# A change to a kernel

A Trainium2 kernel in raw Bass. Each change is traced through the code before it is run; then its result is given, and at the end why.

## The inputs

From the reference program:

~~~python
D_MODEL = 1024
BATCH = 1
SEQ = 512
DEPTH = 1
D_MIX = D_MODEL
EPS = 1e-6
ROPE_THETA = 10000.0
MLA_HEADS = 8
MLA_QK_NOPE = 64
MLA_QK_ROPE = 32
MLA_QK_DIM = MLA_QK_NOPE + MLA_QK_ROPE
MLA_V_DIM = 64
MLA_Q_RANK = 256
MLA_KV_RANK = 128
MLA_WIDTH = MLA_HEADS * MLA_V_DIM
ATTN_BLOCK = 128
RET_HEADS = 8
RET_HEAD_DIM = 64
RET_WIDTH = RET_HEADS * RET_HEAD_DIM
RET_CHUNK = 128
IN_SPLITS = (
    MLA_Q_RANK,
    MLA_KV_RANK,
    MLA_QK_ROPE,
    RET_WIDTH, RET_WIDTH, RET_WIDTH, RET_WIDTH,
)
IN_COLS = sum(IN_SPLITS)
PEER_HEADS = 8
PEER_N_KEYS = 128
PEER_N_EXPERTS = PEER_N_KEYS * PEER_N_KEYS
PEER_KEY_DIM = 256
PEER_HALF = PEER_KEY_DIM // 2
PEER_TOPK = 16
PEER_TOKEN_BLOCK = 128
DEPTH_2 = 2
N_MIXERS = 4
NORM_EPS = 1e-6
HEAD_DIM = 64
NEG_INF = -1e30
POOL_WINDOWS = (2, 4, 8, 16)
POOL_GROUP = D_MODEL // len(POOL_WINDOWS)
DIFF_HEADS = D_MODEL // (2 * HEAD_DIM)
DIFF_SUBLN_EPS = 1e-5
Q_BLOCK = 128
LRU_WIDTH = D_MODEL
LRU_BLOCKS = D_MODEL // HEAD_DIM
def setup_inputs(seed=0):
    out = dict(first_inputs(seed))
    for name, value in second_inputs(seed + 1).items():
        if name != "x":
            out[name + "_2"] = value
    return out
def setup_inputs(seed=0):
    import zlib
    import numpy as np
    out = dict(_drawn_inputs(seed))
    spreads = {}
    factors = {'g_q_norm': 8.0,
     'g_kv_norm': 3.652,
     'g_ret_norm': 11.146,
     'diff_lam_q1_2': 3.364,
     'ffn_conv_b_2': 4.471,
     'g_norm2': 4.142,
     'diff_lam_k2_2': 2.808}
    for name, (base, spread) in spreads.items():
        noise = np.random.default_rng([zlib.crc32(name.encode()), seed]).standard_normal(out[name].shape)
        drawn = base * np.exp(spread * noise) if base else spread * noise
        out[name] = jnp.asarray(drawn.astype(out[name].dtype))
    for name, factor in factors.items():
        out[name] = (out[name] * factor).astype(out[name].dtype)
    return out
~~~

## The kernel

This version passes the check below. Parts that the changes do not touch are left out, as marked.

~~~python
from contextlib import ExitStack
import numpy as np
import concourse.bass as bass
from concourse import mybir
F32 = mybir.dt.float32
F32R = mybir.dt.float32r
I32 = mybir.dt.int32
U32 = mybir.dt.uint32
ACT = mybir.ActivationFunctionType
ALU = mybir.AluOpType
AX = mybir.AxisListType.X
P = 128
D, T = 1024, 512
KT, TT = D // P, T // P
EPS = 1e-6
ROPE_THETA = 10000.0
MLA_H, NOPE, ROPE, MLA_V, Q_RANK = 8, 64, 32, 64, 256
MLA_QK = NOPE + ROPE
RET_H, RET_D = 8, 64
PEER_H, PEER_KEYS, TOPK = 8, 128, 16
N_EXP = PEER_KEYS * PEER_KEYS
DIFF_H, HD = 8, 64
SUBLN_EPS = 1e-5
LAM_INIT = float(0.8 - 0.6 * np.exp(-0.3))
D_FF = 2816
FT = D_FF // P
# ... lines 27 to 30 left out
CHUNK, STAGES, SLOTS = 2048, 2, 4
C_LAT, C_KV, C_RQK, C_RG, C_RV = 0, 1, 2, 6, 8
C_UQ, C_UKV, C_OUT, C_QUERY, C_PEER = 10, 11, 12, 16, 24
# ... lines 34 to 36 left out
C_QKV = C_FFN1 + 2 * FT
C_WO = C_QKV + 12
# ... lines 39 to 47 left out
ONES, IDENT, SWAP64, SWAP96, BLOCKMEAN, CAUSAL, IOTA = range(7)
NTAB = 7
TB = 32
SP = 128
TD = T - SP
SLOT_GROUPS = P // SP
ROUNDS = PEER_H * TOPK // SLOT_GROUPS
# ... lines 55 to 70 left out
def build(nc, A, O):
    out = O.get("out")
    with ExitStack() as ctx:
# ... lines 74 to 79 left out
        xT = sb("xT", [P, KT, T])
        hH = sb("hH", [P, KT, T], F32R)
        hL = sb("hL", [P, KT, T], F32R)
        stage = [sb(f"stage{i}", [P, CHUNK]) for i in range(STAGES)]
        wH = [sb(f"wH{i}", [P, CHUNK], F32R) for i in range(SLOTS)]
        wL = [sb(f"wL{i}", [P, CHUNK], F32R) for i in range(SLOTS)]
        vec = sb("vec", [P, NVEC])
        tab = sb("tab", [P, NTAB, P])
        mod = sb("mod", [P, 48])
        gain1 = sb("gain1", [P, KT])
        gain2 = sb("gain2", [P, KT])
        small = sb("small", [P, 16])
        scr = sb("scr", [P, 9, T])
# ... lines 93 to 98 left out
        sc = small[:, 8:8 + KT]
        ps = ctx.enter_context(nc.psum_tensor("ps", [P, 8, T], F32))
        def col(name, i=0, n=1):
            o, m = VEC[name]
            assert i + n <= m
            return vec[:, o + i:o + i + n]
        with ExitStack() as s1:
            ada = [sb(f"ada{i}", [P, CHUNK], scope=s1) for i in range(4)]
            ada_sum1 = sb("ada_sum1", [P, CHUNK], scope=s1)
# ... lines 108 to 163 left out
        PAD = 8
# ... lines 165 to 182 left out
        ld_const = sem("ld_const")
        ld_x = sem("ld_x")
        ld_ada = [sem(f"ld_ada{i}") for i in range(4)]
# ... lines 186 to 189 left out
        s_ada = sems("ada", "silu", "exp", "summed", "cols", "mod")
        s_norm = sems("norm", "diag", "spread", "sq", "sum", "rec", "root", "xr", "t", "hi", "lo")
        NORMS = (("norm1", KT, 1), ("normq", 2, 1), ("normkv", 1, 1), ("norm2", KT, 1), ("final1", KT, 0),
# ... lines 193 to 199 stand in the diff
            for t in range(TT):
                m = pe.matmul(ps[:, bank + t, 0:weights.shape[1]], sq[:, t * P:(t + 1) * P], weights, start=first,
                              stop=last)
            return m
        FOLDED = ("ffn0", "mix1", "ffn1")
        def norm_out(k):
            return scr[:, (7, 8, 0, 1)[k % 4], :]
        def norm_bank(name):
            return 3 if name in ("mix1", "ffn1") else 0 if name in ("final1", "final2") else 7
        def n_at(name, what):
            at = 0
            for n, tiles, split in NORMS:
                if n == name:
                    return at
                if n == "mix0" and what in ("sq", "sum"):
                    continue
                if what in ("rec", "root"):
                    at += 1
# ... lines 218 to 224 stand in the diff
        s_turn = sems("turn", "proj", "copied", "perm", "roped")
        s_rp = sems("rproj", "proj", "gate", "value")
        s_rt = sems("ret", "scores", "decayed", "y", "ycopied", "ld0", "ld1", "ld2", "ld3")
        s_rn = sems("retn", "mean", "cent", "sq", "var", "rec", "root", "scaled", "spread", "gexp", "gated", "yn", "hi", "lo")
        s_mr = sems("mrope", "proj", "copied", "perm", "roped", "kr")
        s_mk = sems("mkv", "k", "kcopied", "v", "vcopied")
        s_ma = sems("mla", "scores", "negmax", "exp", "probs", "trans", "pt", "o", "hi", "lo")
        s_wo = sems("wout", "proj", "added")
        s_q = sems("query", "keys", "proj", "copied", "scores", "scopied", "top", "negbest", "gexp", "chosen",
# ... lines 234 to 241 left out
        s_f = sems("ffn", "proj", "conv", "gelu", "act", "hi", "lo", "o", "added")
# ... lines 243 to 249 left out
        def load(sp, c, src, c0=None):
            k = c if c0 is None else c0
            n = src.shape[-1]
            if k >= STAGES:
                sp.wait_ge(w_split, c - (STAGES - 1))
            sp.dma_start(stage[k % STAGES][:, 0:n], src).then_inc(ld_stage[k % STAGES], 16)
# ... lines 256 to 280 left out
        def split_hi_at(act, k):
            if k < C_END:
                split_hi(act, k, chunk_len(k))
        def split_lo_at(dve, k):
            if k < C_END:
                split_lo(dve, k, chunk_len(k))
        def three(pe, dst, lh, ll, rh, rl, first, last, begins=False):
            m = pe.matmul(dst, lh, rl, start=first, stop=False)
            if begins:
                m.then_inc(w_begun, 1)
            pe.matmul(dst, ll, rh, start=False, stop=False)
            return pe.matmul(dst, lh, rh, start=False, stop=last)
        def product(pe, k, dst, cols, nkt, width, rH, rL, done, begins, arriving=None):
            wh = wH[k % SLOTS][:, 0:nkt * width].rearrange("p (k n) -> p k n", k=nkt)
            wl = wL[k % SLOTS][:, 0:nkt * width].rearrange("p (k n) -> p k n", k=nkt)
# ... lines 296 to 316 left out
        def pair_rows(m):
            return decay[0][0:RET_H, m * P:(m + 1) * P]
        block = ctx.enter_context(nc.Block())
# ... lines 320 to 337 stand in the diff
            load(sp, C_UKV, A["w_ukv_l"])
            for r in range(16):
# ... lines 340 to 348 stand in the diff
            sp.dma_start(posi[:, :], A["positions_l"][:, T:2 * T].broadcast_to([P, T])).then_inc(ld_const, 16)
            load(sp, C_QUERY, A["w_query_l"][0])
            load(sp, C_QUERY + 1, A["w_query_l"][1])
            sp.wait_ge(s_wo["added"], KT)
            sp.dma_start(keysT[:, :, :], A["keys_l"]).then_inc(s_q["keys"], 16)
# ... lines 354 to 411 left out
            for k in range(4):
                load(sp, C_WO + k, A["w_o_l"][k])
            ffn_loads(1, C_FFN2)
            for k in range(KT):
                sp.wait_ge(s_norm["t"], n_at("final2", "t") + k + 1)
                sp.dma_start(out[:, k, :], xT[:, k, :]).then_inc(stored, 16)
# ... lines 418 to 432 stand in the diff
                if late:
                    act.wait_ge(*late)
                    for k in range(nkt):
                        act.activation(dstH[:, k, :], src(k), ACT.Identity,
                                       scale=col(NORM_GAIN[name], k)).then_inc(s["hi"], 1)
                if squared:
                    squared()
                act.wait_ge(s["rec"], n_at(name, "rec") + 1)
                of, to = (colr[:, 1, :], colr[:, 2, :]) if name in COLUMN else (scr[:, 4, :], scr[:, 3, :])
                act.activation(to, of, ACT.Sqrt).then_inc(s["root"], 1)
                for c in beside:
                    split_hi_at(act, c)
                if mod_at:
                    act.wait_ge(s_ada["mod"], mod_at)
                if name in FOLDED:
                    return
                if name in NORM_GAIN:
                    for k in range(nkt if dstH is not None else 0):
                        act.wait_ge(s["t"], n_at(name, "t") + k + 1)
                        act.activation(dstH[:, k, :], norm_out(k), ACT.Copy).then_inc(s["hi"], 1)
# ... lines 453 to 474 stand in the diff
                act.dma_start(decay4[h % 4], A["decays"][h]).then_inc(s_rt[f"ld{h % 4}"], 16)
            act.wait_ge(s_norm["lo"], n_at("norm1", "lo") + KT)
# ... lines 477 to 550 left out
            for u in range(MLA_H * TT):
# ... lines 552 to 555 left out
                act.activation(scr[:, u % 2, 0:n], ps[:, u % 2, 0:n], ACT.Exp, bias=stats[:, 1, u:u + 1],
                               scale=MLA_QK ** -0.5, accum_out=stats[:, 2, u:u + 1]).then_inc(s_ma["exp"], 1)
                if u >= 2:
                    mla_pt(u - 2)
# ... lines 560 to 570 stand in the diff
                    act.wait_ge(s_q["top"], t - 1)
                act.activation(sc_k[t % 2][:, :, :], ps[:, 2 + t % 2, :].rearrange("p (a n) -> p a n", n=P),
                               ACT.Copy).then_inc(s_q["scopied"], 1)
            for t in range(16):
                if t % 2 == 0:
                    split_hi_at(act, C_QUERY + t // 2 + 2)
                act.wait_ge(s_q["proj"], t + 1)
                if t >= 2:
                    act.wait_ge(s_q["scores"], t - 1)
# ... lines 580 to 701 left out
            norm("ffn0", lambda k: xT[:, k, :], KT, dstH=hH, dstL=hL,
                 ready=(s_p["added"], 0), pairs=True)
# ... lines 704 to 706 left out
            norm("mix1", lambda k: xT[:, k, :], KT, dstH=hH, dstL=hL,
                 ready=(s_f["added"], KT * (FT - 1)))
# ... lines 709 to 731 left out
            for u in range(DIFF_H * TT):
# ... lines 733 to 735 left out
                for c in range(2):
                    act.activation(scr[:, 2 * (u % 2) + c, :], ps[:, 2 * (u % 2) + c, :], ACT.Exp,
                                   bias=dstat[:, 1, u, c:c + 1], scale=HD ** -0.5,
# ... lines 739 to 744 left out
            act.wait_ge(s_dn["sum"], 1)
            act.activation(scr[0:DIFF_H, 5, :], ps[0:DIFF_H, 1, :], ACT.Square,
                           scale=SUBLN_EPS ** 0.5).then_inc(s_dn["eps"], 1)
            act.wait_ge(s_dn["rec"], 1)
            act.activation(scr[0:DIFF_H, 1, :], scr[0:DIFF_H, 0, :], ACT.Sqrt).then_inc(s_dn["root"], 1)
# ... lines 750 to 759 stand in the diff
        @block.vector
        def _(dve):
            chain = Chain(dve, v_chain)
            def rsqrt(var, root, rec_done, root_done, n):
# ... lines 764 to 772 left out
            def diagonal(root, diag):
                dve.tensor_tensor(diag.rearrange("p (t n) -> p t n", t=TT),
                                  tab[:, IDENT, :].unsqueeze(1).broadcast_to([P, TT, P]),
                                  root.unsqueeze(2).broadcast_to([P, TT, P]), ALU.mult).then_inc(s_norm["diag"], 1)
            def column_root(name, nkt):
                s = s_norm
                dve.wait_ge(s["sum"], n_at(name, "sum") + nkt)
                chain(dve.tensor_scalar(colr[:, 0, :], ps[:, column_banks(name)[0]:column_banks(name)[0] + TT, 0],
                                        1.0 / (nkt * P), EPS,
                                        ALU.mult, ALU.add))
                dve.reciprocal(colr[:, 1, :], colr[:, 0, :]).then_inc(s["rec"], 1)
# ... lines 784 to 789 stand in the diff
                    return column_root(name, nkt)
                dve.wait_ge(s["sum"], n_at(name, "sum") + nkt)
# ... lines 792 to 798 stand in the diff
                        dve.wait_ge(s["hi"], n_at(name, "hi") + k + 1)
                        dve.scalar_tensor_tensor(dstL[:, k, :], src(k), col(NORM_GAIN[name], k), dstH[:, k, :],
# ... lines 801 to 808 stand in the diff
                if name in NORM_GAIN:
                    for k in range(nkt):
                        if dst is None and k >= 4:
                            dve.wait_ge(s["lo"], n_at(name, "lo") + k - 3)
                        dve.scalar_tensor_tensor(norm_out(k) if dst is None else dst(k), src(k),
# ... lines 814 to 831 stand in the diff
                mid = float(np.float32(two_pi - hi))
                mid = float((np.float32(mid).view(np.uint32) & np.uint32(0xFFFFF000)).view(np.float32))
                lo = float(np.float32(two_pi - hi - mid))
# ... lines 835 to 851 left out
            def rope(x, swapped, tabs, n, done):
                tmp = scr[0:n, 0, :]
# ... lines 854 to 885 stand in the diff
            split_lo_at(dve, 2)
            split_lo_at(dve, 3)
            for t in range(8):
                if t % 2 == 0:
                    split_lo_at(dve, C_RQK + t // 2 + 2)
                dve.wait_ge(s_turn["perm"], t + 1)
                rope(qk[:, t, :], ps[:, 2 + t % 2, :], lambda q: rope_r[:, q, :], P, s_turn["roped"])
                dve.wait_ge(s_turn["roped"], t + 1)
# ... lines 894 to 900 left out
            chain(dve.tensor_copy(sinkv[:, 22:24], tab[:, BLOCKMEAN, 0:P:RET_D]))
            for j in range(8):
                c, tt = j // TT, j % TT
                dve.wait_ge(s_rp["proj"], 4 + j + 1)
                dve.tensor_copy(rv[:, tt, c * 256:(c + 1) * 256], ps[:, 4 + j % 2, 0:256]).then_inc(s_rp["value"], 1)
# ... lines 906 to 914 stand in the diff
                    w = stage[r % 2][:, j * D:(j + 1) * D]
                    if k == 0:
                        op = dve.tensor_scalar(total[:, :], w, sc[:, 0:1], None, ALU.mult)
                    else:
# ... lines 919 to 925 stand in the diff
                if w >= 2:
                    dve.wait_ge(s_rt["y"], 2 * (w - 1))
                for half in range(2):
                    h = 2 * m + half
                    dve.wait_ge(s_rt["scores"], 2 * w + half + 1)
                    dve.wait_ge(s_rt[f"ld{h % 4}"], 16 * (h // 4 + 1))
                    dve.tensor_tensor(scr[:, 1 + 2 * (w % 2) + half, 0:n], ps[:, ret_bank(w, half), 0:n],
                                      decay4[h % 4][:, 0:n], ALU.mult).then_inc(s_rt["decayed"], 1)
                ada_chunk(w)
                if w in (4, 8):
                    b = w // 4 - 1
# ... lines 937 to 945 stand in the diff
                dve.wait_ge(s_rn["mean"], 2 * b + 2)
                dve.tensor_tensor(y, y, ps[:, 6 * b:6 * b + 2, :], ALU.subtract).then_inc(s_rn["cent"], 1)
            chain(dve.tensor_copy(decay[0][0:RET_H, :].rearrange("p (h n) -> p h n", n=RET_D),
                                  tab[0:RET_H, IDENT, 0:RET_H].unsqueeze(2).broadcast_to([RET_H, RET_H, RET_D])))
            for m in range(4):
                dve.wait_ge(s_rn["sq"], m // 2 + 1)
                op = dve.scalar_tensor_tensor(qk[:, m, :], qk[:, m, :], col("g_ret", m), rg[:, m, :], ALU.mult, ALU.mult)
            chain(op)
            var, recip, root, scale = (scr[0:RET_H, q, :] for q in (1, 2, 3, 4))
# ... lines 955 to 990 left out
                dve.tensor_tensor(hL[:, m, :], ps[:, 4 + m % 2, :], hH[:, m, :], ALU.subtract).then_inc(s_ma["lo"], 1)
# ... lines 992 to 1004 left out
            for k in range(4):
                split_lo_at(dve, C_OUT + k + 2)
                for j in range(2):
                    t = 2 * k + j
# ... lines 1009 to 1016 stand in the diff
                        lambda vals, masked, v, i: dve.max_index(i[:, 0:8], v[:, 0:8], vals),
                        lambda vals, masked, v, i: dve.match_replace(masked, v[:, 0:8], vals, FAR_BELOW),
# ... lines 1019 to 1048 left out
            def row_places():
                for g in range(SLOT_GROUPS):
                    at, own = slice(g * SP, (g + 1) * SP), slice(g * ROUNDS, (g + 1) * ROUNDS)
# ... lines 1052 to 1277 left out
                dve.tensor_tensor(xT[:, d, :], xT[:, d, :], ps[:, 4 + d % 4, :], ALU.add).then_inc(s["added"], 1)
# ... lines 1279 to 1343 left out
            root = scr[:, 6, :].unsqueeze(1).broadcast_to([P, 2, T])
# ... lines 1345 to 1361 left out
            for q in range(2):
                op = dve.tensor_tensor_reduce(out=sinkv[:, 0:HD], in0=lams[:, 2 * q, :], in1=lams[:, 2 * q + 1, :],
                                              scale=1.0, scalar=0.0, op0=ALU.mult, op1=ALU.add,
# ... lines 1365 to 1392 left out
            var, recip, root, scale = (scr[0:DIFF_H, q, :] for q in (2, 0, 1, 4))
# ... lines 1394 to 1402 left out
            for h in range(DIFF_H):
                dve.wait_ge(s_dn["spread"], h + 1)
                dve.scalar_tensor_tensor(dqk[:, h, :], dqk[:, h, :], col("subln"), ps[:, h % 4, :], ALU.mult,
                                         ALU.mult).then_inc(s_dn["yn"], 1)
            for k in range(4):
                split_lo_at(dve, C_WO + k + 2)
                for j in range(2):
# ... lines 1410 to 1415 stand in the diff
            dve.wait_ge(s_f["added"], f_at(1, "added") + KT * FT)
            norm("final2", lambda k: xT[:, k, :], KT, dst=lambda k: xT[:, k, :])
        @block.gpsimd
        def _(pool):
            def norm_low(name, nkt, dstH, dstL, src=None):
                for k in range(nkt):
                    pool.wait_ge(s_norm["hi"], n_at(name, "hi") + k + 1)
                    pool.tensor_tensor(dstL[:, k, :], norm_out(k) if src is None else src(k), dstH[:, k, :],
                                       ALU.subtract).then_inc(s_norm["lo"], 1)
            for m in range(4):
                pool.wait_ge(s_rn["hi"], m + 1)
                pool.tensor_tensor(hL[:, 4 + m, :], qk[:, m, :], hH[:, 4 + m, :], ALU.subtract).then_inc(s_rn["lo"], 1)
# ... lines 1428 to 1436 left out
            for h in range(DIFF_H):
                pool.wait_ge(s_dn["hi"], h + 1)
                pool.tensor_tensor(hL[:, h, :], dqk[:, h, :], hH[:, h, :], ALU.subtract).then_inc(s_dn["lo"], 1)
        @block.tensor
# ... lines 1441 to 1446 stand in the diff
                        token_sums(pe, column_banks(name)[0], scr[:, k % 2, :], tab[:, ONES, 0:1], k == 0, k == nkt - 1
                                   ).then_inc(s["sum"], 1)
                        continue
                    pe.matmul(ps[:, norm_bank(name), :], tab[:, ONES, :], scr[:, k % 2, :], start=k == 0,
                              stop=k == nkt - 1).then_inc(s["sum"], 1)
            def spread_root(name, diag, bank, n):
                pe.wait_ge(s_norm["diag"], n)
                pe.matmul(ps[:, bank, :], tab[:, ONES, :], diag, start=True, stop=True).then_inc(s_norm["spread"], 1)
            def chunk(k, i=0, per=0):
# ... lines 1456 to 1461 stand in the diff
                for f in range(n):
# ... lines 1463 to 1481 stand in the diff
                            s_turn["proj"], t == 2)
            for t in range(9):
                if t < 8:
                    if t % 2 == 0:
                        chunk(C_RQK + t // 2)
                    if t >= 2:
                        pe.wait_ge(s_turn["copied"], 4 + t - 1)
                    else:
                        pe.wait_ge(s_turn["copied"], t + 3)
                    tile(C_RQK + t // 2, t % 2, ps[:, t % 2, :], s_turn["proj"])
# ... lines 1492 to 1503 left out
                tile(C_RG + t // 2, t % 2, ps[:, t % 2, :], s_rp["proj"])
            norm("normkv", 1)
            for j in range(8):
# ... lines 1507 to 1511 left out
                wh = wH[c % SLOTS][:, :].rearrange("p (k n) -> p k n", k=KT)
                wl = wL[c % SLOTS][:, :].rearrange("p (k n) -> p k n", k=KT)
# ... lines 1514 to 1521 left out
            def ret_y(w):
# ... lines 1523 to 1526 left out
                for half in range(2):
                    h, rows = 2 * m + half, slice(half * RET_D, (half + 1) * RET_D)
                    pe.matmul(ps[rows, 4 + m % 2, J * P:T], rv[:, J, h * RET_D:(h + 1) * RET_D],
# ... lines 1530 to 1536 stand in the diff
                if w >= 2:
                    pe.wait_ge(s_rt["decayed"], 2 * (w - 1))
                for half in range(2):
                    rows = slice(half * RET_D, (half + 1) * RET_D)
                    pe.matmul(ps[:, ret_bank(w, half), 0:T - J * P], qk[rows, 4 + m, J * P:(J + 1) * P],
# ... lines 1542 to 1588 left out
            for tt in range(TT):
# ... lines 1590 to 1592 left out
                dst = ps[:, 4 + tt % 2, :].rearrange("p (h n) -> p h n", n=MLA_V)
# ... lines 1594 to 1609 left out
            def mla_out(h):
                pe.wait_ge(s_ma["pt"], TT * (h + 1))
                mm, half = h // 2, (h % 2) * MLA_V
# ... lines 1613 to 1637 left out
                tile(C_OUT + t // 2, t % 2, ps[:, t % 4, :], s_wo["proj"])
# ... lines 1639 to 1641 left out
            def key_scores(t):
                pe.wait_ge(s_q["copied"], t + 1)
                if t >= 2:
                    pe.wait_ge(s_q["scopied"], t - 1)
# ... lines 1646 to 1648 left out
                m.then_inc(s_q["scores"], 1)
            for t in range(16):
                if t % 2 == 0:
# ... lines 1652 to 1658 stand in the diff
            for k in range(KT):
                for g in range(SLOT_GROUPS):
                    dst = ps[g * SP:(g + 1) * SP, 6 + k // 4, k % 4 * P:(k % 4 + 1) * P]
                    pe.matmul(dst, hH[:, k, 0:SP].bitcast(F32), tab[:, IDENT, :], start=True, stop=False)
                    m = pe.matmul(dst, hL[:, k, 0:SP].bitcast(F32), tab[:, IDENT, :], start=False, stop=True)
# ... lines 1664 to 1713 left out
            def peer_pe(s0, i=0, first=False, last=False):
# ... lines 1715 to 1717 left out
                wh = wH[k % SLOTS][:, :].rearrange("p (m d) -> p m d", m=2)
                wl = wL[k % SLOTS][:, :].rearrange("p (m d) -> p m d", m=2)
# ... lines 1720 to 1749 left out
            for t in range(KT):
                g, e = t // 2, slice((t % 2) * P, (t % 2 + 1) * P)
                pe.wait_ge(s_p["win"], g + 1)
                if t >= 4:
                    pe.wait_ge(s_p["added"], t - 3)
                for k in range(2):
                    m = pe.matmul(ps[:, t % 4, :], wp[:, g, k, e], window(g)[:, k, :], start=k == 0, stop=k == 1)
                m.then_inc(s_p["proj"], 1)
            def ffn_pe(l, c, s0, i=0, has_a=True, has_o=True, up=None, down=None):
                s = s_f
                if has_a:
                    k = c + (max(0, 2 * s0 - 1) if up is None else up)
# ... lines 1762 to 1772 stand in the diff
                    pe.wait_ge(s["lo"], f_at(l, "lo") + s0 + 2 * i)
                    par = (s0 - 1) % 2
                    for d in range(KT):
                        if s0 > 1 or d >= 4:
                            pe.wait_ge(s["added"], f_at(l, "added") + KT * (s0 - 1) + d - 3 + 2 * KT * i)
                        cols = slice(d * P, (d + 1) * P)
# ... lines 1779 to 1801 left out
                    tile(C_QKV + t // 2, t % 2, ps[:, t % 2, :], s_turn["proj"], halves_of("mix1") if t == 0 else None)
# ... lines 1803 to 1810 left out
            for j in range(16):
# ... lines 1812 to 1816 left out
                wh = wH[c % SLOTS][:, :].rearrange("p (k n) -> p k n", k=KT)
                wl = wL[c % SLOTS][:, :].rearrange("p (k n) -> p k n", k=KT)
# ... lines 1819 to 1850 left out
            for u in range(DIFF_H * TT):
                h, qt = u // TT, u % TT
                for c in range(2):
                    if u >= 2:
                        pe.wait_ge(s_da["exp"], 2 * (u - 2) + c + 1)
                    half = slice(c * HD, (c + 1) * HD)
# ... lines 1857 to 1875 left out
            for t in range(KT):
                if t % 2 == 0:
                    chunk(C_WO + t // 2)
                if t >= 4:
                    pe.wait_ge(s_wo["added"], KT + t - 3)
                tile(C_WO + t // 2, t % 2, ps[:, 4 + t % 4, :], s_wo["proj"],
                     (lambda q: (s_dn["lo"], q + 1)) if t == 0 else None)
            norm("ffn1", KT)
            ffn_tensor(1, C_FFN2)
# ... lines 1885 to 1891 stand in the diff
    inv64 = np.float32(ROPE_THETA) ** (-np.arange(0, 64, 2, dtype=np.float32) / np.float32(64))
    inv32 = np.float32(ROPE_THETA) ** (-np.arange(0, 32, 2, dtype=np.float32) / np.float32(32))
    p = np.arange(P)
# ... lines 1895 to 1898 left out
    tables = np.zeros((P, NTAB, P), np.float32)
# ... lines 1900 to 1919 left out
def layout(inputs):
    g = {k: np.asarray(v) for k, v in inputs.items()}
    def cols(v):
# ... lines 1923 to 1990 left out
~~~

## The check

Each version is built for the chip and then run in the instruction-level simulator with its race detector on. The run must end, and the outputs must be finite and agree with the reference within bounds. A version can fail by a data race, a semaphore race, a deadlock, NaN or inf, wrong values, a read of memory that it has not written, or a refusal by the build. The simulator fills memory that was never written with NaN and refuses most reads of bytes that still belong to an earlier tile. The race detector takes semaphore waits and drains, with what follows from them, as order. Queue order serves between TensorE's matmuls and transposes, except in the row-tile case below; on another engine it does not order a compute instruction's write after an earlier compute instruction's read, whatever the distance. It also counts as data races, when nothing orders them, two engines on one PSUM bank and 32-partition quadrant, reads included; two matmuls from different row tiles of one tiling mode into one bank and quadrant; and two Pool instructions in which different Q7 cores both read or both write the same 16 partitions, the cores being counted from each operand's start partition. A wait on an engine's compute instruction covers its earlier compute instructions. Most reads of SBUF or PSUM bytes last written under another tensor's name are refused, padding included.

## Change 1, to the kernel above

~~~diff
--- before.py
+++ after.py
@@ -193,7 +193,12 @@
                  ("mix0", KT, 0), ("ffn0", KT, 1), ("mix1", KT, 1), ("ffn1", KT, 1), ("final2", KT, 0))
         NORM_GAIN = {"normq": "g_q", "normkv": "g_kv", "final1": "g_final", "mix0": "mix0", "ffn0": "ffn0",
                      "mix1": "mix1", "ffn1": "ffn1", "final2": "final"}
-        COLUMN = ("norm1", "norm2", "final2")
+        COLUMN = ('norm1', 'norm2', 'final2')
+        RUNNING = ('norm2', 'ffn1')
+        def square(k):
+            return scr[:, (5, 0, 1, 2, 3, 4, 7, 8)[k], :]
+        ADA1 = 2 * KT - 2
+        ADA_LANDED = (3, 2)
         def column_banks(name):
             return (0, 1) if name == "final2" else (4, 6)
         def token_sums(pe, bank, sq, weights, first, last):
@@ -218,7 +223,7 @@
                 elif what == "xr":
                     at += 0 if n in NORM_GAIN else tiles
                 elif what == "t":
-                    at += 0 if n in FOLDED else tiles
+                    at += tiles if n in NORM_GAIN and n not in FOLDED else 0
                 else:
                     at += tiles * split if what in ("hi", "lo") else tiles
         s_tab = sems("ropetab", "arg", "sin")
@@ -320,18 +325,21 @@
         @block.sync
         def _(sp):
             sp.dma_start(vec[:, :], A["vectors"]).then_inc(ld_const, 16)
+            sp.dma_start(tab[:, :, :], A["tables"]).then_inc(ld_const, 16)
+            sp.dma_start(xT[:, :, :], A["x_l"]).then_inc(ld_x, 16)
+            for k in range(KT - 1):
+                if k >= 4:
+                    sp.wait_ge(s_ada["summed"], 2 * (k - 3))
+                sp.dma_start(ada[k % 4][:, :], A["w_ada_l"][k]).then_inc(ld_ada[k % 4], 16)
+            sp.wait_ge(s_ada["summed"], KT)
+            for j in range(2):
+                half = slice(j * D, (j + 1) * D)
+                sp.dma_start(ada[3][:, half], A["w_ada_l"][KT - 1][:, half]).then_inc(ld_ada[3 * (1 - j)], 16)
+            for k in range(2):
+                load(sp, k, [A["w_lat0"], A["w_lat1"]][k])
             sp.dma_start(posi[:, :], A["positions_l"][:, 0:T].broadcast_to([P, T])).then_inc(ld_const, 16)
             sp.dma_start(lams[:, :, :].rearrange("p a b -> p (a b)"),
                          A["lams"].broadcast_to([P, 4 * HD])).then_inc(ld_const, 16)
-            sp.dma_start(tab[:, :, :], A["tables"]).then_inc(ld_const, 16)
-            for k in range(KT):
-                if k == 4:
-                    sp.dma_start(xT[:, :, :], A["x_l"]).then_inc(ld_x, 16)
-                if k >= 4:
-                    sp.wait_ge(s_ada["summed"], k - 3)
-                sp.dma_start(ada[k % 4][:, :], A["w_ada_l"][k]).then_inc(ld_ada[k % 4], 16)
-            for k in range(2):
-                load(sp, k, [A["w_lat0"], A["w_lat1"]][k])
             for k in range(8):
                 load(sp, 2 + k, A["w_ret_l"][k])
             load(sp, C_UQ, A["w_uq_l"])
@@ -340,9 +348,9 @@
                 if r < 2:
                     sp.wait_ge(w_split, C_UQ + r + 1)
                 else:
-                    sp.wait_ge(s_ada["summed"], KT + 2 * (r - 1))
+                    sp.wait_ge(s_ada["summed"], ADA1 + 2 * (r - 1))
                 sp.dma_start(stage[r % 2][:, :], A["w_ada_l"][KT + r]).then_inc(ld_ada[r % 2], 16)
-            sp.wait_ge(s_ada["summed"], KT + 32)
+            sp.wait_ge(s_ada["summed"], ADA1 + 32)
             for k in range(4):
                 load(sp, C_OUT + k, A["w_out_l"][k])
             sp.wait_ge(s_tab["arg"], 3)
@@ -418,15 +426,16 @@
             sp.wait_ge(stored, 16 * KT)
         @block.scalar
         def _(act):
-            def norm(name, src, nkt, gains=None, shifts=None, dstH=None, dstL=None, ready=None, mod_at=None,
-                     late=None, pairs=False, squared=None, beside=()):
+            def norm(name, src, nkt, shifts=None, dstH=None, dstL=None, ready=None, mod_at=None,
+                     late=None, pairs=False, squares=True, squared=None, beside=()):
                 s = s_norm
-                for k in range(nkt):
+                for k in range(nkt if squares else 0):
                     if ready:
                         act.wait_ge(ready[0], ready[1] + (k // 2 * 2 + 2 if pairs else k + 1))
-                    if k >= 2:
+                    if k >= 2 and name not in RUNNING:
                         act.wait_ge(s["sum"], n_at(name, "sum") + k - 1)
-                    act.activation(scr[:, k % 2, :], src(k), ACT.Square).then_inc(s["sq"], 1)
+                    act.activation(square(k) if name in RUNNING else scr[:, k % 2, :], src(k),
+                                   ACT.Square).then_inc(s["sq"], 1)
                     if name in FOLDED and not late:
                         act.activation(dstH[:, k, :], src(k), ACT.Identity,
                                        scale=col(NORM_GAIN[name], k)).then_inc(s["hi"], 1)
@@ -453,22 +462,17 @@
                     return
                 for k in range(nkt):
                     act.wait_ge(s["xr"], n_at(name, "xr") + k + 1)
-                    if k >= 2:
-                        act.wait_ge(s["lo"], n_at(name, "lo") + k - 1)
-                    d = scr[:, 7 + k % 2, :]
-                    act.activation(d, scr[:, k % 2, :], ACT.Identity, scale=gains(k),
-                                   bias=shifts(k)).then_inc(s["t"], 1)
-                    act.wait_ge(s["t"], n_at(name, "t") + k + 1)
-                    act.activation(dstH[:, k, :], d, ACT.Copy).then_inc(s["hi"], 1)
+                    act.activation(dstH[:, k, :], square(k), ACT.Identity, bias=shifts(k)).then_inc(s["hi"], 1)
             def rope_tables(n, tabs):
                 for q in range(2):
                     act.wait_ge(s_tab["arg"], 2 * n + q + 1)
                     act.activation(tabs(q), tabs(q), ACT.Sin).then_inc(s_tab["sin"], 1)
-            act.wait_ge(ld_const, 64)
+            act.wait_ge(ld_const, 32)
             act.activation(sc1[:, :], col("c", 0, 8), ACT.Exp, scale=-1.0).then_inc(s_ada["exp"], 1)
             act.wait_ge(ld_x, 16)
-            norm("norm1", lambda k: xT[:, k, :], KT, lambda k: gain1[:, k:k + 1], lambda k: mod[:, k:k + 1],
-                 dstH=hH, dstL=hL, mod_at=2, beside=(0, 1))
+            norm("norm1", lambda k: xT[:, k, :], KT, lambda k: mod[:, k:k + 1],
+                 dstH=hH, dstL=hL, mod_at=3, beside=(0,))
+            split_hi_at(act, 1)
             def load_decay(h):
                 if h >= 4:
                     act.wait_ge(s_rt["decayed"], 2 * TT * (h // 2 - 1))
@@ -560,11 +564,18 @@
             mla_pt(MLA_H * TT - 2)
             mla_pt(MLA_H * TT - 1)
             mla_hi(MLA_H // 2 - 1)
-            for k in range(4):
-                split_hi_at(act, C_OUT + k + 2)
-            norm("norm2", lambda k: xT[:, k, :], KT, lambda k: gain2[:, k:k + 1], lambda k: mod[:, 24 + k:25 + k],
+            def out_squares(name, c, at):
+                split_hi_at(act, c + 2)
+                split_hi_at(act, c + 3)
+                for k in range(KT):
+                    act.wait_ge(s_wo["added"], at + k + 1)
+                    act.activation(square(k), xT[:, k, :], ACT.Square).then_inc(s_norm["sq"], 1)
+                    if k in (0, 2):
+                        split_hi_at(act, c + 4 + k // 2)
+            out_squares("norm2", C_OUT, 0)
+            norm("norm2", lambda k: xT[:, k, :], KT, lambda k: mod[:, 24 + k:25 + k],
                  dstH=hH, dstL=hL,
-                 ready=(s_wo["added"], 0), mod_at=4)
+                 squares=False, mod_at=5)
             def keys_copy(t):
                 act.wait_ge(s_q["scores"], t + 1)
                 if t >= 2:
@@ -750,10 +761,9 @@
             for h in range(DIFF_H):
                 act.wait_ge(s_dn["yn"], h + 1)
                 act.activation(hH[:, h, :], dqk[:, h, :], ACT.Copy).then_inc(s_dn["hi"], 1)
-            for k in range(4):
-                split_hi_at(act, C_WO + k + 2)
+            out_squares("ffn1", C_WO, KT)
             norm("ffn1", lambda k: xT[:, k, :], KT, dstH=hH, dstL=hL,
-                 ready=(s_wo["added"], KT), late=(s_wo["added"], 2 * KT))
+                 squares=False, late=(s_wo["added"], 2 * KT))
             ffn_scalar(1, C_FFN2)
             norm("final2", lambda k: xT[:, k, :], KT,
                  ready=(s_f["added"], f_at(1, "added") + KT * (FT - 1)))
@@ -784,6 +794,11 @@
                 dve.wait_ge(s["root"], n_at(name, "root") + 1)
                 refine(colr[:, 0, :], colr[:, 2, :], colr[:, 3, :], colr[:, 4, :])
                 diagonal(colr[:, 4, :], scr[:, 6, :])
+            def running_sum(name, k):
+                dve.wait_ge(s_norm["sq"], n_at(name, "sq") + k + 1)
+                if k >= 2:
+                    dve.wait_ge(s_norm["sum"], n_at(name, "sum") + k - 1)
+                dve.tensor_tensor(square(0), square(0), square(k), ALU.add).then_inc(s_norm["sum"], 1)
             def norm_root(name, nkt):
                 s = s_norm
                 if name in COLUMN:
@@ -792,7 +807,7 @@
                 chain(dve.tensor_scalar(scr[:, 2, :], ps[:, norm_bank(name), :], 1.0 / (nkt * P), EPS, ALU.mult,
                                         ALU.add))
                 rsqrt(scr[:, 2, :], scr[:, 6, :], s["rec"], s["root"], n_at(name, "root") + 1)
-            def norm(name, src, nkt, dst=None, dstL=None, dstH=None, rooted=False):
+            def norm(name, src, nkt, dst=None, dstL=None, dstH=None, gains=None, shifts=None):
                 s = s_norm
                 if name in FOLDED:
                     for k in range(nkt):
@@ -801,8 +816,7 @@
                                                  ALU.mult, ALU.subtract).then_inc(s["lo"], 1)
                     norm_root(name, nkt)
                     return
-                if not rooted:
-                    norm_root(name, nkt)
+                norm_root(name, nkt)
                 root = ps[:, column_banks(name)[1], :] if name in COLUMN else scr[:, 6, :]
                 if name in COLUMN:
                     dve.wait_ge(s["spread"], {"norm1": 1, "norm2": 2, "final2": 5}[name])
@@ -814,18 +828,24 @@
                                                  col(NORM_GAIN[name], k), root, ALU.mult,
                                                  ALU.mult).then_inc(s["t"], 1)
                     return
+                scale_rows(name, src, range(nkt), gains, dstL, dstH, shifts)
+            def scale_row(name, src, k, gains):
+                root = ps[:, column_banks(name)[1], :]
+                dve.scalar_tensor_tensor(square(k), src(k), gains(k), root, ALU.mult, ALU.mult).then_inc(s_norm["xr"], 1)
+            def scale_rows(name, src, ks, gains, dstL, dstH, shifts, done=0):
                 def low(k):
-                    dve.wait_ge(s["hi"], n_at(name, "hi") + k + 1)
-                    dve.tensor_tensor(dstL[:, k, :], scr[:, 7 + k % 2, :], dstH[:, k, :],
-                                      ALU.subtract).then_inc(s["lo"], 1)
-                for k in range(nkt):
-                    if k >= 2:
-                        dve.wait_ge(s["t"], n_at(name, "t") + k - 1)
-                    dve.tensor_tensor(scr[:, k % 2, :], src(k), root, ALU.mult).then_inc(s["xr"], 1)
-                    if dst is None and k >= 1:
+                    dve.wait_ge(s_norm["hi"], n_at(name, "hi") + k + 1)
+                    dve.scalar_tensor_tensor(dstL[:, k, :], square(k), shifts(k), dstH[:, k, :], ALU.add,
+                                             ALU.subtract).then_inc(s_norm["lo"], 1)
+                for k in ks:
+                    if k + done < len(ks):
+                        scale_row(name, src, k + done, gains)
+                    if k + done >= 1 and done == 0:
                         low(k - 1)
-                if dst is None:
-                    low(nkt - 1)
+                    if done:
+                        low(k)
+                if not done:
+                    low(ks[-1])
             def rope_args(n, tabs, positions, inv, temps=(5, 6), parts=(0, 1)):
                 two_pi = 2.0 * np.pi
                 hi = float(np.float32(6.28125))
@@ -854,32 +874,56 @@
                 chain(dve.tensor_tensor(tmp, swapped, tabs(1)[0:n], ALU.mult))
                 chain(dve.tensor_tensor(x, x, tabs(0)[0:n], ALU.mult))
                 dve.tensor_tensor(x, x, tmp, ALU.add).then_inc(done, 1)
-            dve.wait_ge(ld_const, 64)
+            dve.wait_ge(ld_const, 32)
             dve.wait_ge(s_ada["exp"], 1)
             chain(dve.tensor_scalar(sc1[:, :], sc1[:, :], 1.0, None, ALU.add))
             chain(dve.reciprocal(sc1[:, :], sc1[:, :]))
             dve.tensor_tensor(sc[:, :], sc1[:, :], col("c", 0, 8), ALU.mult).then_inc(s_ada["silu"], 1)
             dve.wait_ge(s_ada["silu"], 1)
-            for k in range(KT):
-                dve.wait_ge(ld_ada[k % 4], 16 * (k // 4 + 1))
-                if k == 0:
-                    op = dve.tensor_scalar(ada_sum1[:, :], ada[0][:, :], sc[:, 0:1], None, ALU.mult)
-                else:
-                    op = dve.scalar_tensor_tensor(ada_sum1[:, :], ada[k % 4][:, :], sc[:, k:k + 1], ada_sum1[:, :],
-                                                  ALU.mult, ALU.add)
-                op.then_inc(s_ada["summed"], 1)
-                dve.wait_ge(s_ada["summed"], k + 1)
-            norm_root("norm1", KT)
-            split_lo_at(dve, 0)
-            dve.wait_ge(s_ada["cols"], 1)
-            dve.tensor_tensor(mod[:, 0:16], ps[:, 0, 0:16], col("b_ada", 0, 16), ALU.add).then_inc(s_ada["mod"], 1)
-            dve.wait_ge(s_ada["mod"], 1)
             def gain(g, scale, name):
                 chain(dve.tensor_scalar(g[:, :], scale, 1.0, None, ALU.add))
                 dve.tensor_tensor(g[:, :], g[:, :], col(name, 0, 8), ALU.mult).then_inc(s_ada["mod"], 1)
-            gain(gain1, mod[:, 8:16], "g_norm1")
-            norm("norm1", lambda k: xT[:, k, :], KT, dstL=hL, dstH=hH, rooted=True)
+            def ada_part(k, total, n, first):
+                w = ada[k // 2 % 4][:, k % 2 * D:(k % 2 + 1) * D]
+                if first:
+                    op = dve.tensor_scalar(total, w, sc[:, k % KT:k % KT + 1], None, ALU.mult)
+                else:
+                    op = dve.scalar_tensor_tensor(total, w, sc[:, k % KT:k % KT + 1], total, ALU.mult, ALU.add)
+                op.then_inc(s_ada["summed"], 1)
+                dve.wait_ge(s_ada["summed"], n)
+            for k in range(KT):
+                if k % 2 == 0:
+                    dve.wait_ge(ld_ada[k // 2], 16)
+                ada_part(k, ada_sum1[:, D:2 * D], k + 1, k == 0)
+            for k in range(2, KT):
+                if k < KT - 1 and k % 2 == 0:
+                    dve.wait_ge(ld_ada[k // 2], 32)
+                if k == KT - 1:
+                    dve.wait_ge(ld_ada[0], 48)
+                ada_part(KT + k, ada_sum1[:, 0:D], KT + k - 1, k == 2)
+                if k == 2:
+                    norm_root("norm1", KT)
+                if k == 3:
+                    dve.wait_ge(s_ada["cols"], 1)
+                    dve.tensor_tensor(mod[:, 8:16], ps[:, 0, 8:16], col("b_ada", 8, 8), ALU.add).then_inc(s_ada["mod"], 1)
+                    dve.wait_ge(s_ada["mod"], 1)
+                    gain(gain1, mod[:, 8:16], "g_norm1")
+                if k == 5:
+                    dve.wait_ge(s_ada["cols"], 2)
+                    chain(dve.tensor_tensor(mod[:, 0:8], ps[:, 0, 16:24], col("b_ada", 0, 8), ALU.add))
+                    chain(dve.tensor_tensor(mod[:, 0:8], mod[:, 0:8], ps[:, 0, 24:32], ALU.add))
+            norm1 = ("norm1", lambda k: xT[:, k, :])
+            dve.wait_ge(s_ada["mod"], 2)
+            dve.wait_ge(s_norm["spread"], 1)
+            for k in range(2):
+                scale_row(*norm1, k, lambda k: gain1[:, k:k + 1])
+            dve.wait_ge(s_ada["cols"], 3)
+            dve.tensor_tensor(mod[:, 0:8], ps[:, 0, 0:8], mod[:, 0:8], ALU.add).then_inc(s_ada["mod"], 1)
+            split_lo_at(dve, 0)
+            dve.wait_ge(s_ada["mod"], 3)
+            scale_rows(*norm1, range(KT), lambda k: gain1[:, k:k + 1], hL, hH, lambda k: mod[:, k:k + 1], done=2)
             split_lo_at(dve, 1)
+            dve.wait_ge(ld_const, 64)
             dve.wait_ge(s_norm["lo"], n_at("norm1", "lo") + KT)
             rope_args(0, lambda q: rope_r[:, q, :], posi[:, :], col("inv64"))
             rope_sign(0, lambda q: rope_r[:, q, :], col("sign64"))
@@ -906,9 +950,9 @@
             split_lo_at(dve, C_RV + 2)
             split_lo_at(dve, C_RV + 3)
             def ada_chunk(r):
-                dve.wait_ge(ld_ada[r % 2], 16 * (KT // 4 + r // 2 + 1))
+                dve.wait_ge(ld_ada[r % 2], 16 * (ADA_LANDED[r % 2] + r // 2 + 1))
                 if r % 4 == 0 and r >= 8:
-                    dve.wait_ge(s_ada["cols"], r // 4)
+                    dve.wait_ge(s_ada["cols"], r // 4 + 2)
                 total = ada_sum[r // 4 % 2]
                 for j in range(2):
                     k = 2 * (r % 4) + j
@@ -919,7 +963,7 @@
                         op = dve.scalar_tensor_tensor(total[:, :], w, sc[:, k:k + 1], total[:, :], ALU.mult,
                                                       ALU.add)
                     op.then_inc(s_ada["summed"], 1)
-                    dve.wait_ge(s_ada["summed"], KT + 2 * r + j + 1)
+                    dve.wait_ge(s_ada["summed"], ADA1 + 2 * r + j + 1)
             for w in range(RET_H // 2 * TT):
                 m, J = w // TT, w % TT
                 n = T - P * J
@@ -937,9 +981,9 @@
                     dve.wait_ge(s_rn["gexp"], b + 1)
                     dve.tensor_tensor(rg[:, 2 * b:2 * b + 2, :], rg[:, 2 * b:2 * b + 2, :], gate,
                                       ALU.mult).then_inc(s_rn["gated"], 1)
-            dve.wait_ge(s_ada["cols"], 5)
+            dve.wait_ge(s_ada["cols"], 7)
             dve.tensor_tensor(mod[:, 16:48], ps[:, 3, 16:48], col("b_ada", 16, 32), ALU.add).then_inc(s_ada["mod"], 1)
-            dve.wait_ge(s_ada["mod"], 3)
+            dve.wait_ge(s_ada["mod"], 4)
             gain(gain2, mod[:, 32:40], "g_norm2")
             for b in range(2):
                 y = qk[:, 2 * b:2 * b + 2, :]
@@ -1009,8 +1053,12 @@
                     dve.wait_ge(s_wo["proj"], t + 1)
                     dve.scalar_tensor_tensor(xT[:, t, :], ps[:, t % 4, :], mod[:, 16 + t:17 + t], xT[:, t, :],
                                              ALU.mult, ALU.add).then_inc(s_wo["added"], 1)
+                    if t >= 2:
+                        running_sum("norm2", t - 1)
+            running_sum("norm2", KT - 1)
             dve.wait_ge(s_wo["added"], KT)
-            norm("norm2", lambda k: xT[:, k, :], KT, dstL=hL, dstH=hH)
+            norm("norm2", lambda k: xT[:, k, :], KT, dstL=hL, dstH=hH, gains=lambda k: gain2[:, k:k + 1],
+                 shifts=lambda k: mod[:, 24 + k:25 + k])
             def top16(rows):
                 for q, step in enumerate((
                         lambda vals, masked, v, i: dve.max(v[:, 0:8], vals),
@@ -1410,6 +1458,9 @@
                     t = 2 * k + j
                     dve.wait_ge(s_wo["proj"], KT + t + 1)
                     dve.tensor_tensor(xT[:, t, :], xT[:, t, :], ps[:, 4 + t % 4, :], ALU.add).then_inc(s_wo["added"], 1)
+                    if t >= 2:
+                        running_sum("ffn1", t - 1)
+            running_sum("ffn1", KT - 1)
             dve.wait_ge(s_wo["added"], KT + KT)
             norm("ffn1", lambda k: xT[:, k, :], KT, dstL=hL, dstH=hH)
             ffn_vector(1, C_FFN2)
@@ -1441,6 +1492,14 @@
         def _(pe):
             def norm(name, nkt):
                 s = s_norm
+                if name in RUNNING:
+                    pe.wait_ge(s["sum"], n_at(name, "sum") + nkt - 1)
+                    if name in COLUMN:
+                        m = token_sums(pe, column_banks(name)[0], square(0), tab[:, ONES, 0:1], True, True)
+                    else:
+                        m = pe.matmul(ps[:, norm_bank(name), :], tab[:, ONES, :], square(0), start=True, stop=True)
+                    m.then_inc(s["sum"], 1)
+                    return
                 for k in range(nkt):
                     pe.wait_ge(s["sq"], n_at(name, "sq") + k + 1)
                     if name in COLUMN:
@@ -1456,6 +1515,17 @@
                 pe.wait_ge(w_split, k + 1 + i * per)
             def tile(k, j, dst, done, arriving=None):
                 product(pe, k, dst, slice(j * P, (j + 1) * P), KT, 256, hH, hL, done, j == 0, arriving)
+            def pair(k, dsts, done, arriving):
+                wh = wH[k % SLOTS][:, :].rearrange("p (k n) -> p k n", k=KT)
+                wl = wL[k % SLOTS][:, :].rearrange("p (k n) -> p k n", k=KT)
+                for q in range(KT):
+                    pe.wait_ge(*arriving(q))
+                    for j in range(2):
+                        cols = slice(j * P, (j + 1) * P)
+                        m = three(pe, dsts[j], wh[:, q, cols], wl[:, q, cols], hH[:, q, :], hL[:, q, :], q == 0,
+                                  q == KT - 1, j == 0 and q == 0)
+                        if q == KT - 1:
+                            m.then_inc(done, 1)
             def halves_of(name):
                 return lambda q: (s_norm["lo"], n_at(name, "lo") + q + 1)
             def mod_cols(bank, first, weights, n):
@@ -1463,19 +1533,28 @@
                     m = pe.matmul(ps[:, bank, first + f:first + f + 1], weights[:, f * P:(f + 1) * P],
                                   tab[:, ONES, 0:1], start=True, stop=True)
                 m.then_inc(s_ada["cols"], 1)
-            pe.wait_ge(ld_const, 64)
+            pe.wait_ge(ld_const, 32)
             norm("norm1", KT)
             pe.wait_ge(s_ada["summed"], KT)
-            mod_cols(0, 0, ada_sum1, 16)
+            mod_cols(0, 8, ada_sum1[:, D:2 * D], KT)
+            pe.wait_ge(ld_ada[0], 32)
+            for k in range(2):
+                for f in range(KT):
+                    m = pe.matmul(ps[:, 0, 16 + 8 * k + f:17 + 8 * k + f], ada[0][:, k * D + f * P:k * D + (f + 1) * P],
+                                  sc[:, k:k + 1], start=True, stop=True)
+            m.then_inc(s_ada["cols"], 1)
             spread_root("norm1", scr[:, 6, :], 6, 1)
-            pe.wait_ge(s_ada["mod"], 1)
+            pe.wait_ge(s_ada["summed"], ADA1)
+            mod_cols(0, 0, ada_sum1[:, 0:D], KT)
+            pe.wait_ge(s_ada["mod"], 3)
             for t in range(4):
                 if t % 2 == 0:
                     chunk(C_LAT + t // 2)
                 if t >= 2:
                     pe.wait_ge(s_turn["copied"], t - 1)
                 if t < 2:
-                    tile(C_LAT, t, ps[:, t % 2, :], s_turn["proj"], halves_of("norm1") if t == 0 else None)
+                    if t == 0:
+                        pair(C_LAT, (ps[:, 0, :], ps[:, 1, :]), s_turn["proj"], halves_of("norm1"))
                 else:
                     n = P if t == 2 else MLA_QK
                     product(pe, C_KV, ps[0:n, t % 2, :], slice((t - 2) * P, (t - 2) * P + n), KT, 224, hH, hL,
@@ -1530,7 +1609,7 @@
                               scr[:, 1 + 2 * (w % 2) + half, 0:T - J * P], start=J == 0,
                               stop=J == TT - 1).then_inc(s_rt["y"], 1)
             def late_mod(g):
-                pe.wait_ge(s_ada["summed"], KT + 8 * (g + 1))
+                pe.wait_ge(s_ada["summed"], ADA1 + 8 * (g + 1))
                 mod_cols(3, 16 + 8 * g, ada_sum[g % 2], 8)
             for w in range(RET_H // 2 * TT):
                 m, J = w // TT, w % TT
@@ -1652,7 +1731,10 @@
                     chunk(C_QUERY + t // 2)
                 if t >= 2:
                     pe.wait_ge(s_q["copied"], t - 1)
-                tile(C_QUERY + t // 2, t % 2, ps[:, t % 2, :], s_q["proj"], halves_of("norm2") if t == 0 else None)
+                if t == 0:
+                    pair(C_QUERY, (ps[:, 0, :], ps[:, 1, :]), s_q["proj"], halves_of("norm2"))
+                elif t >= 2:
+                    tile(C_QUERY + t // 2, t % 2, ps[:, t % 2, :], s_q["proj"])
                 if t >= 1:
                     key_scores(t - 1)
             key_scores(15)
@@ -1762,11 +1844,12 @@
                     chunk(k, i, 4)
                     if s0 >= 2:
                         pe.wait_ge(s["act"], f_at(l, "act") + s0 - 1 + 2 * i)
-                    for m in range(2):
+                    if c == k:
+                        pair(k, (ps[:, 0, :], ps[:, 1, :]), s["proj"], halves_of(f"ffn{l}"))
+                    for m in range(2 if c != k else 0):
                         if isinstance(i, int) and s0 == 1 and m == 1:
                             pe.wait_ge(s_norm["rec"], n_at(f"ffn{l}", "rec") + 1)
-                        tile(k, m, ps[:, 2 * (s0 % 2) + m, :], s["proj"],
-                             halves_of(f"ffn{l}") if c == k and m == 0 else None)
+                        tile(k, m, ps[:, 2 * (s0 % 2) + m, :], s["proj"])
                 if has_o:
                     k = c + (2 * s0 if down is None else down)
                     chunk(k, i, 4)
@@ -1885,7 +1968,7 @@
             norm("final2", KT)
             spread_root("final2", scr[:, 6, :], 1, 5)
 def ada_chunks(w):
-    a = w[:, 0:2 * D].reshape(KT, P, 2 * D)
+    a = w[:, 0:2 * D].reshape(KT // 2, 2, P, 2, D)[:, :, :, ::-1].transpose(3, 0, 2, 1, 4).reshape(KT, P, 2 * D)
     b = w[:, 2 * D:].reshape(KT // 2, 2, P, 4, D).transpose(3, 0, 2, 1, 4).reshape(2 * KT, P, 2 * D)
     return np.concatenate([a, b], axis=0)
 def constants():
~~~

### Trace

1. The diff, hunk by hunk.
 - `RUNNING`, `square(k)` (scr rows 5,0,1,2,3,4,7,8), `ADA1 = 14` and `ADA_LANDED = (3, 2)` are added.
 - `n_at("t")` drops the mod norms.
 - SP: the load order changes, chunk 7 is split over `ld_ada[3]` and `ld_ada[0]`, and `posi`/`lams` move later.
 - ACT: norms lose the `t` step, and `out_squares` is added.
 - DVE: `running_sum`, `scale_row(s)` and `ada_part` are added, and the modulation sums are split.
 - PE: a running norm, `pair`, and three `mod_cols`-like groups on bank 0.
 - Host: `ada_chunks` reorders its first eight chunks.

2. Host layout. The reshape to (4,2,P,2,D) with the half reversed, then transposed to (half, pair, P, j, D), puts scale columns in chunks 0..3 and shift columns in chunks 4..7. Each chunk holds two row tiles. `ada_part(k)` reads `ada[k // 2 % 4][:, k % 2 * D:...]`: k=0 gives ada[0] left, k=7 gives ada[3] right, and KT+2=10 gives ada[1] left (chunk 5). The values are right. Shift tiles 0 and 1 (chunk 4 in ada[0]) go to PE with `sc[:, k:k + 1]`, so nothing is summed twice.

3. Counts of `summed`: scale gives 1..8, then n = KT+k-1 for k=2..7 gives 9..14, which is ADA1. Later chunks give 14+2r+j+1, matching the SP and PE constants. `cols`: 3 early groups in place of 1, so 5 becomes 7 and r//4 becomes r//4+2. `mod`: 1 scale, 2 gain1, 3 shift, 4 late, 5 gain2. All agree.

4. Buffer reuse on SP. Chunk 4 waits `summed` 2, chunk 5 waits 4, chunk 6 waits 6, and chunk 7 waits 8. Each is issued after DVE finished both halves of the same buffer. No overwrite arises here.

5. Is `ld_const` at 32 met by the right two transfers? vec and tab are issued first. `posi` and `lams` follow `sp.wait_ge(s_ada["summed"], KT)`, which follows DVE's own wait for 32. The count was already 32 before they start, so PE's wait cannot be filled by them. DVE later waits 64 before reading `posi`.

6. Is `ld_ada[0]` as clean? Its increments are chunk 0 (16), chunk 4 (16) and chunk 7's right half (16), since 3*(1-1)=0. PE runs `pe.wait_ge(ld_ada[0], 32)` to read chunk 4. Chunk 7 is issued after `summed` 8, which needs chunks 0..3 only. Nothing makes SP wait for chunk 4. Both transfers can be in flight on one semaphore, and the Trainium skill's DMA page says that completion is not FIFO per issuing engine and that two DMAs in flight sharing a semaphore can pass a wait early. So the 32 can be filled by chunk 0 and chunk 7b. This is a semaphore fault. DVE's wait for 48 needs all three and is sound; `ld_ada[3]` at 32 is sound because chunk 3 was consumed first.

7. PSUM bank 0 in the same region. PE issues `mod_cols(0, 8, ada_sum1[:, D:2 * D], KT)`, which raises `cols` to 1. It then waits only on `ld_ada[0]` and writes `ps[:, 0, 16 + 8 * k + f:...]`, columns 16..31 of bank 0, all four quadrants, raising `cols` to 2. DVE, at k == 3, runs `dve.wait_ge(s_ada["cols"], 1)` and reads `ps[:, 0, 8:16]`, the same bank.

8. Could anything put DVE's read after PE's second group? Before k=3, DVE waits on `ld_ada[1]` 32, on norm1's `sum` and `root`, and on `summed`. PE's norm1 sums precede the first group. None of these follows the second group, and `cols` 1 is reached before it starts.

9. Could anything put the second group after DVE's read? PE would need a wait on `mod` 1 or on `summed` 12 or more. Before these matmuls, after norm1's sums, it has `summed` 8 and `ld_ada[0]` 32 alone. The wait on `spread_root`'s diagonal comes after them. The old code had a single group, with PE's next bank-0 write behind `mod` 1; the new order has no counterpart for the first read. The PSUM page of the skill has engines colliding by bank and quadrant even at disjoint columns, so distinct columns do not help. This is an unordered bank conflict.

10. The other two bank-0 meetings. At k == 5 DVE waits `cols` 2 and reads 16..31 in chained instructions; PE's third group waits `summed` 14, which comes later on DVE and covers earlier ones. The final read waits `cols` 3, and `pair` writes bank 0 only after `mod` 3, which that read raises. Both close.

11. Scratch rows in norm1: rows 0 and 1 are squares, free after `column_root` waits all 8 sums. `scale_row` writes 5, 0, then 1, 2, 3, 4, 7, 8; the diagonal in row 6 is untouched. ACT waits `xr` k+1 before reading, and DVE waits `hi` before `low`. No conflict shows.

12. Running sums: for k=1, DVE waits `sq` 2 and adds row 0 into row 5. For k>=2 it waits its previous add. Seven adds plus PE's one increment make the eight that `n_at` counts; PE waits for 7. For ffn1, `norm_root` overwrites row 2 only after `sum` reaches 8. The earlier MLA and differential readers of these rows lie partly in left-out lines, so that handover is not settled here.

13. `pair`: two accumulations in banks 0 and 1, each opened by its own start at q == 0, so neither clears the other. `done` is raised twice and `w_begun` once per chunk, as the tiles did. t=1 is skipped in both loops. The order is complete.

14. Weighing. Two faults stand: the ambiguous `ld_ada[0]` wait for 32, and DVE's read of bank 0 against PE's second group. The bank conflict has no order in either direction on any schedule, and both accesses come early, around k == 3, likely before chunk 7's right half has landed. It should be the first thing reported, as a data race on PSUM bank 0; the semaphore race is the nearest alternative.

Verdict before the run: it fails with a data race (chance of passing: 7 in 100).

### Result

The version failed with a semaphore race.

~~~text
SemaphoreRace: SP (I-67) increments semaphore 102:ld_ada0 from 32 to 48 and is not ordered after PE (I-8311)'s wait for it >= 32, which can be met by SP (I-60) (incremented it to 32) and also by this update: on hardware the wait may pass after either.
~~~

## Trying a fix

Step 6 found it: SP (I-60) is chunk 4, SP (I-67) chunk 7's right half, PE (I-8311) the `ld_ada[0]` wait for 32. SP must await chunk 4's landing first; no new semaphore is needed. Steps 7 to 9's bank 0 conflict is mended by DVE waiting for `cols` 2.

~~~diff
--- before.py
+++ after.py
@@ -333,4 +333,5 @@
                 sp.dma_start(ada[k % 4][:, :], A["w_ada_l"][k]).then_inc(ld_ada[k % 4], 16)
             sp.wait_ge(s_ada["summed"], KT)
+            sp.wait_ge(ld_ada[0], 32)
             for j in range(2):
                 half = slice(j * D, (j + 1) * D)
@@ -905,5 +906,5 @@
                     norm_root("norm1", KT)
                 if k == 3:
-                    dve.wait_ge(s_ada["cols"], 1)
+                    dve.wait_ge(s_ada["cols"], 2)
                     dve.tensor_tensor(mod[:, 8:16], ps[:, 0, 8:16], col("b_ada", 8, 8), ALU.add).then_inc(s_ada["mod"], 1)
                     dve.wait_ge(s_ada["mod"], 1)
~~~

The increment to 48 now follows both increments that PE's wait counts, so it cannot stand in for chunk 4. DVE's first bank 0 read now follows PE's second group, and the third group still waits for `summed` 14. Neither wait closes a cycle: chunk 4 needs only `summed` 2, and the second group needs nothing after k == 3. The main remaining risk is the scratch handover to `out_squares`, which rests partly on left-out lines. Chance of passing: 80 in 100.

The patched version passed the check.

The run confirms the patch as a whole under this check; it was not run on a chip, and neither wait was tested alone. The patch cures both faults. It gives up overlap: `ada[3]`'s left half also waits for chunk 4's landing, though it raises `ld_ada[3]`, and `gain1` waits for PE's second group. The SP wait could stand before the right half alone.

## Why change 1 failed

A wait must not be satisfiable by an update that is ordered neither after the wait nor after the increments it counted; the message states the first half. Before the change, only DVE waited on these semaphores in this region, and SP reused one only after DVE had consumed the buffer's earlier chunk.

The second fault was not reported by a run. Its rule comes from the check and the PSUM page: two engines on one bank and quadrant need an order, even at disjoint columns. The old single group had PE's next bank 0 write behind `mod` 1.

A chip could be harmed: the DMA page says two transfers in flight on one semaphore can fill a wait before the earlier data has landed, and PE would then read stale weights.

The trace in hindsight. Step 6 found the exact fault and its mechanism. Step 14 went wrong: it ranked the bank conflict first, taking both accesses, "around k == 3", as likely before chunk 7's right half has landed, without checking. On PE, `pe.wait_ge(ld_ada[0], 32)` stands before the matmuls into `ps[:, 0, 16 + 8 * k + f:...]`, so the ambiguous wait precedes the write that would collide. That wait is also unordered on every schedule, since no line of the failing version orders SP's last early increment after it or after chunk 4's landing. The message does not show how the checker orders its reports.

The patched version also orders the read of steps 7 to 9, so its pass does not show whether the checker would have named that conflict.

Step 10's k == 5 reading stands: PE's third group waits for `summed` 14, which DVE raises only afterwards. Step 9's `summed` 12 should be 11: DVE raises 10 before the bank read at k == 3 and 11 after it, at k = 4. Its conclusion stands. Step 6's list of increments leaves out the later `stage` transfers on `ld_ada[0]`, which does not change its finding.

To carry over. When a transfer is put on a semaphore, or a wait on it is added, list every increment and check that each one the wait does not count is ordered after that wait, or after the increments it counts. Where two faults stand, report both.
